# A change to a kernel

A Trainium2 kernel in Tile. Each change is traced through the code before it is run; then its result is given, and at the end why.

## The inputs

From the reference program:

~~~python
D_MODEL = 1024
BATCH = 1
SEQ = 512
DEPTH = 1
CTX_LEN = 256
GRID_W = 64
CONV_W = 1024
CONV_K = 31
LRU_W = 1024
LRU_HEADS = 16
LRU_HD = LRU_W // LRU_HEADS
LRU_CONV_K = 4
LRU_PAD = ((LRU_CONV_K - 1) // 2, LRU_CONV_K // 2)
LRU_C = 8.0
FFN_W = 2560
FFN_K = 3
N_MOD = 6
EPS = 1e-6
IN_W = 2 * CONV_W + 2 * LRU_W + 2 * D_MODEL
SPLIT_IN = (2 * CONV_W, 2 * CONV_W + LRU_W, 2 * CONV_W + 2 * LRU_W)
kernel_name = 'hybrid_conformer_rglru_prefix_dit'
_drawn_inputs = setup_inputs
def setup_inputs(seed: int = 0) -> dict:
    key = jax.random.key(seed)
    ks = jax.random.split(key, 32)
    def nrm(k, shape, scale):
        return jax.random.normal(k, shape, jnp.float32) * scale
    def gain(k, shape):
        return 1.0 + 0.05 * jax.random.normal(k, shape, jnp.float32)
    u = jax.random.uniform(ks[21], (DEPTH, 2, LRU_W), jnp.float32, minval=0.9, maxval=0.999)
    a = u ** (1.0 / LRU_C)
    lam = jnp.log(a) - jnp.log1p(-a)
    return {
        'x': nrm(ks[0], (BATCH, SEQ, D_MODEL), 1.0),
        'c': nrm(ks[1], (BATCH, D_MODEL), 1.0),
        'ctx': nrm(ks[2], (BATCH, CTX_LEN, D_MODEL), 1.0),
        'c_ctx': nrm(ks[3], (D_MODEL,), 1.0),
        'w_ada': nrm(ks[4], (DEPTH, D_MODEL, N_MOD * D_MODEL), 0.5 * D_MODEL ** -0.5),
        'b_ada': nrm(ks[5], (DEPTH, N_MOD * D_MODEL), 0.02),
        'g_pre_mix': gain(ks[6], (DEPTH, D_MODEL)),
        'g_post_mix': gain(ks[7], (DEPTH, D_MODEL)),
        'g_pre_ffn': gain(ks[8], (DEPTH, D_MODEL)),
        'g_post_ffn': gain(ks[9], (DEPTH, D_MODEL)),
        'w_in': nrm(ks[10], (DEPTH, D_MODEL, IN_W), D_MODEL ** -0.5),
        'dw_conv': nrm(ks[11], (DEPTH, CONV_K, CONV_W), CONV_K ** -0.5),
        'ln_conv_g': gain(ks[12], (DEPTH, CONV_W)),
        'ln_conv_b': nrm(ks[13], (DEPTH, CONV_W), 0.02),
        'w_proj_conv': nrm(ks[14], (DEPTH, CONV_W, D_MODEL), CONV_W ** -0.5),
        'lru_conv_w': nrm(ks[15], (DEPTH, LRU_CONV_K, LRU_W), LRU_CONV_K ** -0.5),
        'lru_conv_b': nrm(ks[16], (DEPTH, LRU_W), 0.02),
        'w_rgate': nrm(ks[17], (DEPTH, 2, LRU_HEADS, LRU_HD, LRU_HD), LRU_HD ** -0.5),
        'b_rgate': nrm(ks[18], (DEPTH, 2, LRU_W), 0.02),
        'w_igate': nrm(ks[19], (DEPTH, 2, LRU_HEADS, LRU_HD, LRU_HD), LRU_HD ** -0.5),
        'b_igate': nrm(ks[20], (DEPTH, 2, LRU_W), 0.02),
        'lru_lambda': lam,
        'w_proj_lru': nrm(ks[22], (DEPTH, LRU_W, D_MODEL), LRU_W ** -0.5),
        'w_out': nrm(ks[23], (DEPTH, D_MODEL, D_MODEL), D_MODEL ** -0.5),
        'w_up': nrm(ks[24], (DEPTH, D_MODEL, 2 * FFN_W), D_MODEL ** -0.5),
        'dw_ffn': nrm(ks[25], (DEPTH, FFN_K, FFN_K, 2 * FFN_W), 1.0 / FFN_K),
        'w_down': nrm(ks[26], (DEPTH, FFN_W, D_MODEL), FFN_W ** -0.5),
    }
def setup_inputs(seed=0):
    import zlib
    import numpy as np
    out = dict(_drawn_inputs(seed))
    spreads = {}
    factors = {'g_pre_mix': 3.248,
     'g_post_mix': 3.648,
     'g_pre_ffn': 2.975,
     'g_post_ffn': 3.782,
     'ln_conv_g': 24.687,
     'ln_conv_b': 59.267,
     'lru_conv_b': 2.753,
     'b_rgate': 26.615,
     'b_igate': 23.385}
    for name, (base, spread) in spreads.items():
        noise = np.random.default_rng([zlib.crc32(name.encode()), seed]).standard_normal(out[name].shape)
        drawn = base * np.exp(spread * noise) if base else spread * noise
        out[name] = __import__('jax').numpy.asarray(drawn.astype(out[name].dtype))
    for name, factor in factors.items():
        out[name] = (out[name] * factor).astype(out[name].dtype)
    return out
~~~

## The kernel

This version passes the check below. Parts that the changes do not touch are left out, as marked.

~~~python
from contextlib import ExitStack
import concourse.bass as bass
import concourse.tile as tile
from concourse import mybir
from concourse._compat import with_exitstack
from concourse.masks import make_identity
F32 = mybir.dt.float32
F32R = mybir.dt.float32r
AF = mybir.ActivationFunctionType
ALU = mybir.AluOpType
PSUM = bass.MemoryType.PSUM
D = 1024
NB = 8
T = 512
TC = 256
TA = T + TC
FW = 20
GW = 64
GH = T // GW
EPS = 1e-6
_COLS = [("b_ada", 48), ("g_pre_mix", 8), ("g_post_mix", 8), ("g_pre_ffn", 8), ("g_post_ffn", 8),
         ("ln_g", 8), ("ln_b", 8), ("lru_b", 8), ("b_r", 16), ("b_i", 16), ("lam", 16), ("c", 8), ("c_ctx", 8),
         ("lru_w", 32), ("dw31", 248), ("dw9", 360)]
_OFF = {}
_n = 0
for _name, _w in _COLS:
    _OFF[_name] = (_n, _w)
    _n += _w
NP = _n
@with_exitstack
def backbone_kernel(es: ExitStack, tc: tile.TileContext, x, ctxt, par, wadq, wada, win, wgate, wpc, wpl, wout,
                    wup, wdn, out):
    nc = tc.nc
    V, S, G, PE = nc.vector, nc.scalar, nc.gpsimd, nc.tensor
    es.enter_context(tc.manual_schedule())
    const = es.enter_context(tc.tile_pool(name="const", bufs=1))
    ring = es.enter_context(tc.tile_pool(name="ring", bufs=1))
    tmp = es.enter_context(tc.tile_pool(name="tmp", bufs=4))
    st = es.enter_context(tc.tile_pool(name="st", bufs=4))
    pa = es.enter_context(tc.tile_pool(name="pa", bufs=1))
    pd = es.enter_context(tc.tile_pool(name="pd", bufs=1))
    es_g = ExitStack()
    pg = es_g.enter_context(tc.tile_pool(name="pg", bufs=1))
    ps_cv = es.enter_context(tc.tile_pool(name="ps_cv", bufs=2, space=PSUM))
    ps_mm = es.enter_context(tc.tile_pool(name="ps_mm", bufs=2, space=PSUM))
    P = const.tile([128, NP], F32, name="P")
    nc.sync.dma_start(out=P, in_=par)
    def col(name, i=0, n=None):
        o, w = _OFF[name]
        return P[:, o + i:o + (w if n is None else i + n)]
    idn = const.tile([128, 128], F32, name="idn")
    make_identity(nc, idn)
    ones = const.tile([128, 128], F32, name="ones")
    G.memset(ones, 1.0)
    mones = const.tile([128, 128], F32, name="mones")
    G.memset(mones, 1.0 / D)
    def flat(t):
        return t.rearrange("p a b -> p (a b)") if len(t.shape) == 3 else t
    def mm2(name):
        return ps_mm.tile([128, 1024], F32, tag="mm2", name=name)
    def mm1(name):
        return ps_mm.tile([128, 512], F32, tag="mm1", name=name)
    turn = [0]
    def mm_any(name):
        turn[0] += 1
        return mm1(name) if turn[0] % 2 else mm2(name)[:, 0:512]
    def cv_tile(name):
        return ps_cv.tile([128, 512], F32, tag="cv", name=name)
    def t_tile(name):
        return tmp.tile([128, 512], F32, tag="t", name=name)
    seq, index, raws, ready, pos = [], {}, {}, {}, {"dma": 0, "cvt": 0}
    def queue(key, src, shape, dst=None, raw=False, eng=G):
        index[key] = len(seq)
        seq.append((src, shape, dst, raw, eng))
    def dma_to(i):
        while pos["dma"] < min(len(seq), i + 1):
            n = pos["dma"]
            src, shape = seq[n][:2]
            if n < 5:
                raws[n] = pq.tile([128] + shape, F32, tag="wa", bufs=10, name="raw")
            else:
                raws[n] = ring.tile([128] + shape, F32, tag="raw", bufs=3, name="raw")
            nc.sync.dma_start(out=raws[n], in_=src)
            pos["dma"] += 1
    def cvt_to(i):
        while pos["cvt"] < min(len(seq), i + 1):
            n = pos["cvt"]
            dma_to(n)
            _, shape, dst, raw, eng = seq[n]
            if raw:
                ready[n] = raws.pop(n)
            else:
                if dst is None:
                    hl = (ring.tile([128] + shape, F32R, tag="whi", bufs=4, name="whi"),
                          ring.tile([128] + shape, F32R, tag="wlo", bufs=4, name="wlo"))
                else:
                    hl = dst()
                t = raws.pop(n)
                S.activation(out=flat(hl[0]), in_=flat(t), func=AF.Copy)
                eng.tensor_sub(flat(hl[1]), flat(t), flat(hl[0]))
                ready[n] = hl
            pos["cvt"] += 1
    def W(key, look=2, ahead=2):
        i = index[key]
        cvt_to(i + look)
        dma_to(i + look + ahead)
        return ready[i]
    def mm3(o, lh, ll, rh, rl, first, last):
        PE.matmul(o, lh, rh, start=first, stop=False)
        PE.matmul(o, lh, rl, start=False, stop=False)
        PE.matmul(o, ll, rh, start=False, stop=last)
    def split(src, hi, lo, eng=None):
        S.activation(out=hi, in_=src, func=AF.Copy)
        (eng or V).tensor_sub(lo, src, hi)
    def block(ps, w, rh, rl, ks=range(NB)):
        hi, lo = w
        for k in ks:
            mm3(ps, hi[:, k, :], lo[:, k, :], rh[:, k, :], rl[:, k, :], k == 0, k == NB - 1)
    def rstd_of(ss, name):
        sd = st.tile([128, 1], F32, tag="sd", name="sd" + name)
        S.activation(out=sd, in_=ss, func=AF.Sqrt, scale=1.0 / D, bias=EPS)
        r = st.tile([128, 1], F32, tag="rs", name="rs" + name)
        V.reciprocal(r, sd)
        return r
    es_r = ExitStack()
    ph = es_r.enter_context(tc.tile_pool(name="ph", bufs=1, side="right", reuse_waits="tile"))
    es_q = ExitStack()
    pq = es_q.enter_context(tc.tile_pool(name="pq", bufs=1, side="right", reuse_waits="tile"))
    xs = pg.tile([128, 4, D], F32, tag="g", name="xs")
    xnT = pd.tile([128, NB, T], F32, tag="d", name="xnT")
    Ahi = pa.tile([128, NB, T], F32R, name="Ahi")
    Alo = pa.tile([128, NB, T], F32R, name="Alo")
    chi = ph.tile([128, NB, TC], F32R, name="chi")
    clo = ph.tile([128, NB, TC], F32R, name="clo")
    w0h = ph.tile([128, NB, 128], F32R, name="w0h")
    w0l = ph.tile([128, NB, 128], F32R, name="w0l")
    wb = [NB, 128]
    queue(("xr", 0), win[16], wb, lambda: (w0h, w0l))
    queue(("g", 0), win[8], wb)
    queue(("v", 0), win[0], wb)
    queue(("g", 1), win[9], wb, eng=V)
    queue(("v", 1), win[1], wb)
# ... lines 143 to 171 left out
    def norm_a(src_rows, slot, junk):
        nc.sync.dma_start(out=slot, in_=src_rows)
        ss = st.tile([128, 1], F32, tag="ss", name="ss")
        S.activation(out=junk, in_=slot, func=AF.Square, accum_out=ss)
        r = rstd_of(ss, "x")
        V.tensor_scalar(out=slot, in0=slot, scalar1=r, scalar2=None, op0=ALU.mult)
    def norm_b(slot, dst):
        for h in range(2):
            ps = cv_tile("tp_ps")
            for k in range(4):
                PE.transpose(ps[:, 128 * k:128 * k + 128], slot[:, 512 * h + 128 * k:512 * h + 128 * k + 128], idn)
            V.tensor_copy(dst[:, 4 * h:4 * h + 4, :], ps.rearrange("p (k t) -> p k t", k=4))
    sT = const.tile([128, NB, 32], F32, name="sT")
    G.memset(sT, 0.0)
    for v, nm in ((0, "c"), (1, "c_ctx")):
        S.activation(out=sT[:, :, v:v + 1], in_=col(nm).unsqueeze(2), func=AF.Silu)
    xrp = []
    for i in range(2):
        t = ph.tile([128, 773], F32, name=f"xrp{i}")
        G.memset(t, 0.0)
        xrp.append(t)
    for t in range(5):
        if t < 4:
            norm_a(x[128 * t:128 * t + 128, :], xs[:, t, :], flat(Alo[:, 2 * t:2 * t + 2, :]))
        if t:
            norm_b(xs[:, t - 1, :], xnT[:, :, 128 * t - 128:128 * t])
    adl = const.tile([128, 48], F32, name="adl")
    adc = const.tile([128, 16], F32, name="adc")
    ggb = const.tile([128, D], F32, name="ggb")
    gsl = const.tile([128, 8], F32, name="gsl")
    gsc = const.tile([128, 8], F32, name="gsc")
    wq = {}
    def ada_load(q):
        for k2 in range(4):
            wq[q, k2] = pq.tile([128, 2, 512], F32, tag="wa", bufs=10, name="wa")
            nc.sync.dma_start(out=wq[q, k2], in_=wadq[q, :, 2 * k2:2 * k2 + 2, :])
    adp = {}
    def ada_mm(q):
        adp[q] = big = cv_tile("ada_ps")
        acc = big[:, 0:128]
        for k2 in range(4):
            w = wq[q, k2]
            for k in range(2):
                for j in range(4):
                    PE.matmul(acc[32 * j:32 * j + 32, :], sT[:, 2 * k2 + k, :], w[:, k, 128 * j:128 * j + 128],
                              start=k2 == 0 and k == 0, stop=k2 == 3 and k == 1)
        adp[q] = big, t_tile("R")
        V.tensor_copy(adp[q][1][:, 0:128], acc)
    def ada_h(q):
        big, R = adp[q]
        tp = big[:, 128:256]
        PE.transpose(tp, R[:, 0:128], idn)
        tv = tp.rearrange("p (m j v) -> p m j v", m=2, j=2)
        for v, dst, gs in ((0, adl, gsl), (1, adc, gsc)):
            V.tensor_add(dst[:, 0:16].rearrange("p (m b) -> p m b", m=2)[:, :, 2 * q:2 * q + 2], tv[:, :, :, v],
                         col("b_ada", 0, 16).rearrange("p (m b) -> p m b", m=2)[:, :, 2 * q:2 * q + 2])
            V.scalar_tensor_tensor(out=gs[:, 2 * q:2 * q + 2], in0=dst[:, 8 + 2 * q:10 + 2 * q], scalar=1.0,
                                   in1=col("g_pre_mix", 2 * q, 2), op0=ALU.add, op1=ALU.mult)
            if v == 0:
                hs = []
                for k in (2 * q, 2 * q + 1):
                    h = t_tile("h")
                    V.tensor_scalar(out=h, in0=xnT[:, k, :], scalar1=gsl[:, k:k + 1], scalar2=adl[:, k:k + 1],
                                    op0=ALU.mult, op1=ALU.add)
                    hs.append(h)
                for k, h in zip((2 * q, 2 * q + 1), hs):
                    split(h, Ahi[:, k, :], Alo[:, k, :])
    def ada_step(k, w, acc):
        s = sT[:, k, 0:1]
        if k == 0:
            V.tensor_scalar(out=acc, in0=w, scalar1=s, scalar2=None, op0=ALU.mult)
        else:
            V.scalar_tensor_tensor(out=acc, in0=w, scalar=s, in1=acc, op0=ALU.mult, op1=ALU.add)
    def ada_cols(m, acc, big=None):
        big = cv_tile("ada_cp") if big is None else big
        for j in range(4):
            PE.matmul(big[32 * j:32 * j + 32, 0:256], ones[:, 0:32], acc[:, 256 * j:256 * j + 256], start=True, stop=True)
        R = t_tile("R2")
        V.tensor_copy(R[:, 0:256], big[:, 0:256])
        def rest():
            tp = big[:, 256:512]
            for q in range(2):
                PE.transpose(tp[:, 128 * q:128 * q + 128], R[:, 128 * q:128 * q + 128], idn)
            V.tensor_add(adl[:, 8 * m:8 * m + 8].rearrange("p (j q) -> p j q", q=2),
                         tp.rearrange("p (q j v) -> p j q v", q=2, j=4)[:, :, :, 0],
                         col("b_ada", 8 * m, 8).rearrange("p (j q) -> p j q", q=2))
        return rest
    def ada_rows(m, gain, dst, big=None):
        cl = adl[:, 8 * m:8 * m + 8]
        V.tensor_mul(cl, cl, col(gain))
# ... lines 262 to 265 left out
        def rest(ns=(0, 1)):
            for n in ns:
                ps = cv_tile("row_ps") if big is None else big
                PE.matmul(ps, ones, dg[n], start=True, stop=True)
                S.activation(out=dst[:, 512 * n:512 * n + 512], in_=ps, func=AF.Copy)
        return rest
    glu = pg.tile([128, NB, T + 30], F32, tag="g", name="glu")
    G.memset(glu[:, :, 0:15], 0.0)
    G.memset(glu[:, :, T + 15:T + 30], 0.0)
    n_glu = [0]
    def gate_act(ps):
        t = t_tile("tg")
        S.activation(out=t, in_=ps, func=AF.Tanh, scale=0.5)
        return t
    def gate_mul(t, ps, dst):
        V.scalar_tensor_tensor(out=dst, in0=t, scalar=1.0, in1=ps, op0=ALU.add, op1=ALU.mult)
    def glu_mul(t, ps, b):
        gate_mul(t, ps, glu[:, b, 15:15 + T])
        n_glu[0] = b + 1
    psA, psC = mm2("xr_ps"), mm2("vg_ps")
    psB = [mm1("g_ps"), mm1("v_ps")]
    first = [(("xr", 0), psA[:, 0:512]), (("g", 0), psB[0]), (("v", 0), psB[1]),
             (("g", 1), psC[:, 512:1024]), (("v", 1), psC[:, 0:512])]
    def firsts(bl, qs):
        for q in qs:
            for n in bl:
                key, ps = first[n]
                block(ps, ready[index[key]], Ahi, Alo, (2 * q, 2 * q + 1))
    def decay_rates():
        lam, e, w, z2 = col("lam"), P[:, _OFF["c"][0]:_OFF["c"][0] + 16], nshalf, shalf
        S.activation(out=e, in_=lam, func=AF.Abs)
        S.activation(out=e, in_=e, func=AF.Exp, scale=-1.0)
        G.tensor_scalar(out=w, in0=e, scalar1=2.0, scalar2=None, op0=ALU.add)
        V.reciprocal(w, w)
        G.tensor_mul(w, w, e)
        G.tensor_mul(z2, w, w)
        terms = [1.0 / (2 * i + 1) for i in range(9)]
        G.tensor_scalar(out=y, in0=z2, scalar1=terms[8], scalar2=terms[7], op0=ALU.mult, op1=ALU.add)
        for i in range(6, -1, -1):
            G.tensor_mul(y, y, z2)
            G.tensor_scalar(out=y, in0=y, scalar1=terms[i], scalar2=None, op0=ALU.add)
        G.tensor_mul(y, y, w)
        G.tensor_scalar(out=e, in0=lam, scalar1=-0.5, scalar2=0.0, op0=ALU.mult, op1=ALU.max)
        G.tensor_add(y, y, e)
        G.tensor_scalar(out=shalf, in0=y, scalar1=8.0, scalar2=None, op0=ALU.mult)
        G.tensor_scalar(out=nshalf, in0=y, scalar1=-8.0, scalar2=None, op0=ALU.mult)
        V.tensor_scalar(out=hb, in0=hb, scalar1=0.5, scalar2=None, op0=ALU.mult)
        V.tensor_scalar(out=col("dw31"), in0=col("dw31"), scalar1=0.5, scalar2=None, op0=ALU.mult)
    shalf = const.tile([128, 16], F32, name="shalf")
    nshalf = const.tile([128, 16], F32, name="nshalf")
    y = const.tile([128, 16], F32, name="y")
    hb = P[:, _OFF["b_r"][0]:_OFF["b_r"][0] + 32]
    ada_load(0)
    dma_to(1)
    ada_load(1)
    dma_to(4)
    ada_load(2)
    ada_load(3)
    dma_to(7)
    cvt_to(1)
    ada_mm(0)
    ada_h(0)
    firsts((0, 1), (0,))
    cvt_to(4)
    ada_mm(1)
    ada_h(1)
    firsts((2, 3, 4), (0,))
    firsts((0, 1), (1,))
    ada_mm(2)
    firsts((2,), (1,))
    ada_h(2)
    firsts((3, 4), (1,))
    ada_mm(3)
    firsts((0,), (2,))
    ada_h(3)
    xc_tok = [pq.tile([128, D], F32, tag="wa", bufs=10, name="xc_tok") for _ in range(2)]
    for t in range(2):
        norm_a(ctxt[128 * t:128 * t + 128, :], xc_tok[t], flat(clo[:, 4 * t:4 * t + 4, :]))
    wa = [pq.tile([128, D], F32, tag="wa", bufs=10, name="wa2") for _ in range(NB)]
    for k in range(NB):
        nc.sync.dma_start(out=wa[k], in_=wada[0, :, k, :])
    firsts((1, 2, 3, 4), (2,))
    tps = {}
    for t in range(2):
        tps[0, t] = cv_tile("tc_ps")
        for k in range(4):
            PE.transpose(tps[0, t][:, 128 * k:128 * k + 128], xc_tok[t][:, 128 * k:128 * k + 128], idn)
    firsts((1, 2), (3,))
    for g in range(2):
        if g:
            for t in range(2):
                tps[1, t] = cv_tile("tc_ps")
                for k in range(4):
                    PE.transpose(tps[1, t][:, 128 * k:128 * k + 128], xc_tok[t][:, 512 + 128 * k:640 + 128 * k], idn)
            firsts((0, 3, 4), (3,))
        for p in range(2):
            h = t_tile("h").rearrange("p (a t) -> p a t", a=2)
            for a in range(2):
                for t in range(2):
                    k = 4 * g + 2 * p + a
                    S.activation(out=h[:, a, 128 * t:128 * t + 128],
                                 in_=tps[g, t][:, 256 * p + 128 * a:256 * p + 128 * a + 128], func=AF.Identity,
                                 scale=gsc[:, k:k + 1], bias=adc[:, k:k + 1])
            k = 4 * g + 2 * p
            split(h, chi[:, k:k + 2, :], clo[:, k:k + 2, :])
            ada_step(k // 2, wa[k // 2], ggb)
        if g == 0:
            cvt_to(5)
            tb = gate_act(psB[0])
            decay_rates()
    cvt_to(7)
    for k in range(4, NB):
        ada_step(k, wa[k], ggb)
    tcc = gate_act(psC[:, 512:1024])
    block(psA[:, T:TA], ready[0], chi, clo)
    glu_mul(tb, psB[1], 0)
# ... lines 382 to 387 left out
    pl = es_r.enter_context(tc.tile_pool(name="pl", bufs=2, side="right", reuse_waits="tile"))
    lacc = [None]
    def conv31():
        for b0 in range(0, NB, 2):
# ... lines 392 to 408 left out
            if b0 == 2:
                lacc[0] = st.tile([128, T], F32, tag="lnacc", bufs=1, name="lnsum")
# ... lines 411 to 414 left out
    def ln_add(b0):
        for b in (b0, b0 + 1):
            G.tensor_add(lacc[0], lacc[0], glu[:, b, 0:T])
    n_off = 12
    off = {"k": 0}
    def offload(n):
        for _ in range(min(n, 2 * n_off - off["k"])):
            k, b = 30 - off["k"] // 2, 6 + off["k"] % 2
            sc = col("dw31", 31 * b + k, 1)
            a = off["acc"][:, 512 * b - 3072:512 * b - 2560]
            o = a if k == 30 else off["prod"][:, 512 * b - 3072:512 * b - 2560]
            S.activation(out=o, in_=glu[:, b, k:k + T], func=AF.Copy, scale=sc)
            if k != 30:
                G.tensor_add(a, a, o)
            off["k"] += 1
    rec = pd.tile([128, NB, T], F32, tag="d", name="rec")
    filler = conv31()
    def fill(n):
        for _ in range(n):
            if not next(filler, False):
                return
    xcs, lru, was = {}, {}, {}
    def xr_post(b, ps, n=1):
        pad = xrp[b % 2]
        S.activation(out=pad[:, 1:1 + T], in_=ps[:, 0:T], func=AF.Copy)
        S.activation(out=pad[:, 515:515 + TC], in_=ps[:, T:TA], func=AF.Copy)
        lw = [col("lru_w", 4 * b + k, 1) for k in range(4)]
        xw = pl.tile([128, 770], F32, tag="xw", bufs=1, name="xw")
        S.activation(out=xw, in_=pad[:, 0:770], func=AF.Identity, scale=lw[0], bias=col("lru_b", b, 1))
# ... lines 444 to 446 left out
        xc = pl.tile([128, TA], F32, tag="xc", name="xc")
        V.scalar_tensor_tensor(out=xc[:, 0:T], in0=pad[:, 3:3 + T], scalar=lw[3], in1=xw[:, 0:T],
                               op0=ALU.mult, op1=ALU.add)
        V.scalar_tensor_tensor(out=xc[:, T:TA], in0=pad[:, 517:517 + TC], scalar=lw[3], in1=xw[:, 514:770],
                               op0=ALU.mult, op1=ALU.add)
        xcs[b] = xc
    def xc_split(b):
        xh = pl.tile([128, TA], F32R, tag="xh", bufs=1, name="xh")
        xl = pl.tile([128, TA], F32R, tag="xl", bufs=1, name="xl")
        split(xcs[b], xh, xl, G)
        xcs[b] = (xcs[b], xh, xl)
    def gates(b, d):
        _, xh, xl = xcs[b]
        gh, gl = ready[index["gate", b]]
        for q in range(2):
            ps = mm2("gate_ps")
            for a0, a1 in ((0, T), (T, TA)):
                mm3(ps[:, a0:a1], gh[:, 2 * d + q, :], gl[:, 2 * d + q, :], xh[:, a0:a1], xl[:, a0:a1], True, True)
            lru[b, d, q] = ps
    def gates_act(b, d):
        i = 8 * d + b
        for q in range(2):
            t = pl.tile([128, TA], F32, tag=f"tg{q}", name=f"tg{q}")
            S.activation(out=t, in_=lru[b, d, q][:, 0:TA], func=AF.Tanh, scale=0.5, bias=hb[:, 16 * q + i:16 * q + i + 1])
            lru[b, d, q] = t
        tr, ti = lru[b, d, 0], lru[b, d, 1]
        a = pl.tile([128, TA], F32, tag="a", name="a")
        S.activation(out=a, in_=tr, func=AF.Exp, scale=nshalf[:, i:i + 1], bias=nshalf[:, i:i + 1])
        S.activation(out=tr, in_=tr, func=AF.Tanh, scale=shalf[:, i:i + 1], bias=shalf[:, i:i + 1])
        e2 = pl.tile([128, TA], F32, tag="e2", name="e2")
        (V if b == 7 else G).tensor_mul(e2, a, a)
        lru[b, d] = (a, e2)
    def gates_dve(b, d):
        tr, ti = lru[b, d, 0], lru[b, d, 1]
        a, e2 = lru[b, d]
        V.scalar_tensor_tensor(out=ti, in0=ti, scalar=1.0, in1=xcs[b][0], op0=ALU.add, op1=ALU.mult)
        fill(1)
        V.scalar_tensor_tensor(out=e2, in0=e2, scalar=1.0, in1=tr, op0=ALU.add, op1=ALU.mult)
    def scans_act(b):
        for d in range(2):
            e2 = lru[b, d][1]
            S.activation(out=e2, in_=e2, func=AF.Sqrt, scale=0.25)
    def scans(b):
        u = []
        for d in range(2):
            (V if b == 7 else (V, G)[d]).tensor_mul(lru[b, d, 1], lru[b, d, 1], lru[b, d][1])
            u.append(lru[b, d, 1])
        av = [lru[b, d][0] for d in range(2)]
        hf, hb = lru[b, 0, 0], lru[b, 1, 0]
        V.tensor_tensor_scan(hf[:, T:TA], av[0][:, T:TA], u[0][:, T:TA], 0.0, ALU.mult, ALU.add)
        V.tensor_tensor_scan(rec[:, b, :], av[0][:, 0:T], u[0][:, 0:T], hf[:, TA - 1:TA], ALU.mult, ALU.add)
        V.tensor_tensor_scan(hb[:, TA - 1::-1], av[1][:, TA - 1::-1], u[1][:, TA - 1::-1], 0.0, ALU.mult, ALU.add)
        (V if b == 7 else G).tensor_add(rec[:, b, :], rec[:, b, :], hb[:, 0:T])
    gts = {}
    def gt_block(b):
        gts[b] = mm2("gt_ps")[:, 0:512] if b in (4, 5) else mm1("gt_ps")
        block(gts[b], W(("gt", b)), Ahi, Alo)
    def gt_act(b):
        t = t_tile("ge") if b < 4 else sa[:, b, :]
        S.activation(out=t, in_=gts[b], func=AF.Gelu_apprx_tanh)
        gts[b] = t
    def gt_post(bs, eng=G):
        for b in bs:
            V.tensor_mul(gts[b], gts[b], rec[:, b, :])
        for b in bs:
            split(gts[b], rgh[:, b, :], rgl[:, b, :], eng)
# ... lines 513 to 515 left out
    for b in range(1, NB):
# ... lines 517 to 545 left out
        if 2 <= b <= 5:
            for k in (2 * b - 4, 2 * b - 3):
                was[k] = pl.tile([128, D], F32, tag="wa", name="wa")
# ... lines 549 to 571 left out
    scans_act(NB - 2)
    gates(7, 0)
# ... lines 574 to 591 left out
    pw1 = es_o.enter_context(tc.tile_pool(name="pw1", bufs=1, side="right", reuse_waits="tile"))
    es_s = ExitStack()
    prs = es_s.enter_context(tc.tile_pool(name="prs", bufs=1, side="right", reuse_waits="tile"))
    psa = es_s.enter_context(tc.tile_pool(name="psa", bufs=1, side="right", reuse_waits="tile"))
    rgh = prs.tile([128, NB, T], F32R, tag="h", name="rgh")
    rgl = prs.tile([128, NB, T], F32R, tag="l", name="rgl")
    off["acc"] = pw1.tile([128, D], F32, tag="wo2h", name="off_acc")
    off["prod"] = pw1.tile([128, D], F32, tag="wo2l", name="off_prod")
    sa = psa.tile([128, NB, T], F32, name="sa")
# ... lines 601 to 611 left out
    yb = pd.tile([128, NB, T], F32, tag="d", name="yb")
    turn[0] = 1
    for b in range(NB):
        psg, ps = mm_any("gb_ps"), mm_any("yb_ps")
# ... lines 616 to 623 left out
    gs2 = const.tile([128, 8], F32, name="gs2")
    gap = {}
    def ga_mm(b, ks=range(NB)):
        if b not in gap:
            gap[b] = mm_any("ga_ps"), W(("ga", b))
        block(*gap[b], Ahi, Alo, ks)
    def ga_act(b):
        S.activation(out=sa[:, b, :], in_=gap[b][0], func=AF.Tanh, scale=0.5)
    def ada_dma(k):
        was[k] = pw1.tile([128, D], F32, tag=f"wo{k // 2 % 2}{'hl'[k % 2]}", name="wa")
        nc.sync.dma_start(out=was[k], in_=wada[2, :, k, :])
    def ada4(ks):
        for k in ks:
            ada_step(k, was[k], ggb)
            if k < 4:
                ada_dma(k + 4)
# ... lines 640 to 648 left out
    PE.matmul(mean, mones, lacc[0], start=True, stop=True)
    ga_mm(3, range(4, NB))
    ga_act(3)
    ga_mm(4)
    ga_mm(5, range(4))
    sq = prs.tile([128, NB, T], F32, tag="l", name="sq")
    for b in range(NB):
        u = glu[:, b, 0:T]
        V.tensor_sub(u, u, mean)
        S.activation(out=sq[:, b, :], in_=u, func=AF.Square)
        if b in (3, 5):
# ... lines 660 to 664 left out
    big = cv_tile("var")
# ... lines 666 to 669 left out
    rv = st.tile([128, 4], F32, tag="rv", bufs=1, name="rv")
    S.activation(out=rv, in_=big[:, 0:4], func=AF.Sqrt, bias=EPS)
# ... lines 672 to 674 left out
        V.tensor_scalar(out=dg[:, 128 * t:128 * t + 128], in0=idn, scalar1=rv[:, t:t + 1], scalar2=None, op0=ALU.mult)
    rl = cv_tile("rstd")
    PE.matmul(rl, ones, dg, start=True, stop=True)
    ga_mm(5, range(6, NB))
    ada4(range(2, 4))
    ga_mm(6)
    slh = prs.tile([128, NB, T], F32R, tag="h", name="slh")
    sll = prs.tile([128, NB, T], F32R, tag="l", name="sll")
    def ln_lo(b):
        V.tensor_sub(sll[:, b, :], glu[:, b, 0:T], slh[:, b, :])
# ... lines 685 to 687 left out
        S.activation(out=u, in_=u, func=AF.Silu, scale=col("ln_g", b, 1), bias=col("ln_b", b, 1))
        S.activation(out=slh[:, b, :], in_=u, func=AF.Copy)
# ... lines 690 to 698 left out
    for b in range(4, NB):
        ga_act(b)
    wog = pg.tile([128, 4, D], F32R, tag="g", name="wog")
    def wo_dst(k):
        if k < 3:
            return (pw1.tile([128, D], F32R, tag=f"wo{k}h", name=f"wo{k}h"),
                    pw1.tile([128, D], F32R, tag=f"wo{k}l", name=f"wo{k}l"))
        if k < 5:
            return wog[:, 2 * k - 6, :], wog[:, 2 * k - 5, :]
        if k < 6:
            return (ring.tile([128, D], F32R, tag="whi", bufs=4, name="whi"),
                    ring.tile([128, D], F32R, tag="wlo", bufs=4, name="wlo"))
        return pw2.tile([128, D], F32R, name=f"wo{k}h"), pw2.tile([128, D], F32R, name=f"wo{k}l")
    def ya_post(b, ps):
        t = t_tile("mm")
        V.scalar_tensor_tensor(out=t, in0=sa[:, b, :], scalar=1.0, in1=ps, op0=ALU.add, op1=ALU.mult)
        V.tensor_add(t, t, yb[:, b, :])
        split(t, Ahi[:, b, :], Alo[:, b, :])
    for b in range(NB):
        ps = mm_any("ya_ps")
# ... lines 719 to 732 left out
    pw2 = es_2.enter_context(tc.tile_pool(name="pw2", bufs=1, side="right", reuse_waits="tile"))
    px = es_2.enter_context(tc.tile_pool(name="px", bufs=2, side="right", reuse_waits="tile"))
    cvt_to(index["wo", 7])
    x2 = pd.tile([128, 4, D], F32, tag="d", name="x2")
    nc.sync.dma_start(out=x2, in_=x.rearrange("(t p) d -> p t d", p=128))
    xns = {}
    def proj(t):
        sl = slice(128 * t, 128 * t + 128)
        ps = mm2("y_ps")
        for k in range(NB):
            wh, wl = ready[index["wo", k]]
            for n in range(2):
                ns = slice(512 * n, 512 * n + 512)
                mm3(ps[:, ns], Ahi[:, k, sl], Alo[:, k, sl], wh[:, ns], wl[:, ns], k == 0, k == NB - 1)
        return ps
    def norm2(t, ps):
        jk = px.tile([128, D], F32, tag="jk", bufs=1, name="jk")
        xw = px.tile([128, D], F32, tag="xw", name="xw2")
        ss = st.tile([128, 1], F32, tag="ss", name="ssy")
        S.activation(out=jk, in_=ps, func=AF.Square, scale=0.5, accum_out=ss)
        V.scalar_tensor_tensor(out=xw, in0=ps, scalar=0.5, in1=ggb, op0=ALU.mult, op1=ALU.mult)
        r = rstd_of(ss, "y")
        V.scalar_tensor_tensor(out=x2[:, t, :], in0=xw, scalar=r, in1=x2[:, t, :], op0=ALU.mult, op1=ALU.add)
        ss = st.tile([128, 1], F32, tag="ss", name="ssx2")
        S.activation(out=jk, in_=x2[:, t, :], func=AF.Square, accum_out=ss)
        r = rstd_of(ss, "h")
        V.tensor_scalar(out=xw, in0=x2[:, t, :], scalar1=r, scalar2=None, op0=ALU.mult)
        xns[t] = xw
    def h2(t):
        sl = slice(128 * t, 128 * t + 128)
        for h in range(2):
            hf = px.tile([128, 4, 128], F32, tag="hf", name="hf")
# ... lines 765 to 781 left out
        ps = proj(t)
# ... lines 783 to 792 left out
    ps = mm2("up_ps")
    for s in range(2):
        ups[1, s] = ps[:, 512 * s:512 * s + 512]
    def up_half(i, s, sl):
        block(ups[i, s][:, sl], ready[index["up", i, s]], Ahi[:, :, sl], Alo[:, :, sl])
# ... lines 798 to 804 left out
    pz = es.enter_context(tc.tile_pool(name="pz", bufs=1, side="right", reuse_waits="tile"))
    zall = pz.tile([128, 4, GH + 2, GW + 2], F32, tag="z", name="zall")
    G.memset(zall[:, :, 0:GH + 2:GH + 1, :], 0.0)
    G.memset(zall[:, :, 1:GH + 1, 0:GW + 2:GW + 1], 0.0)
    zp = [zall[:, i] for i in range(4)]
    def down(i, w, dst, tbs, first, last):
        hi, lo = w
        for t in tbs:
            sl = slice(128 * t, 128 * t + 128)
            mm3(dst[t], ach[:, i, sl], acl[:, i, sl], hi[:, i % 2, :], lo[:, i % 2, :], first, last)
    def down1(i):
        down(i, W(("dn", i // 2)), dn, range(4), i == 0, i == FW - 1)
    zz, cc, fo = {}, {}, {}
    def up_post(i, s, ps):
        z = zp[(2 * i + s) % 4]
        S.activation(out=z[:, 1:1 + GH, 1:1 + GW], in_=ps.rearrange("p (r c) -> p r c", c=GW), func=AF.Copy)
        c = pz.tile([128, GH, GW], F32, tag="cc", bufs=2, name="cc")
        S.activation(out=c, in_=ps.rearrange("p (r c) -> p r c", c=GW), func=AF.Copy,
                     scale=col("dw9", 9 * (i + FW * (1 - s)) + 4, 1))
        zz[i, s], cc[i, s] = z, c
    def act_silu(i):
        S.activation(out=fo[i, 0], in_=fo[i, 0], func=AF.Silu)
    def act_mul(i):
        V.tensor_mul(fo[i, 0], fo[i, 0], fo[i, 1])
        S.activation(out=ach[:, i, :], in_=fo[i, 0], func=AF.Copy)
    def act_lo(i):
        V.tensor_sub(acl[:, i, :], fo[i, 0], ach[:, i, :])
    def conv9(i, hooks):
        cv = [cv_tile("cv9").rearrange("p (r c) -> p r c", c=GW) for _ in range(2)]
        for n, k in enumerate((0, 1, 2, 3, 5, 6, 7, 8)):
            for s in range(2):
                o = cv[s]
                if n == 7:
                    fo[i, s] = t_tile("fo")
                    o = fo[i, s].rearrange("p (r c) -> p r c", c=GW)
                V.scalar_tensor_tensor(out=o, in0=zz[i, s][:, k // 3:k // 3 + GH, k % 3:k % 3 + GW],
                                       scalar=col("dw9", 9 * (i + FW * (1 - s)) + k, 1),
                                       in1=cc[i, s] if n == 0 else cv[s], op0=ALU.mult, op1=ALU.add)
            if n in hooks:
                hooks[n]()
# ... lines 845 to 849 left out
    pact = es.enter_context(tc.tile_pool(name="pact", bufs=1, side="right", reuse_waits="tile"))
    ach = pact.tile([128, FW, T], F32R, name="ach")
    acl = pact.tile([128, FW, T], F32R, name="acl")
    def w2_dst(j):
        if 2 <= j <= 5:
            o = 2 * (j - 2)
            return Ahi[:, o:o + 2, :], Alo[:, o:o + 2, :]
        w2 = pz.tile([128, 4, 512], F32R, tag="z", name="w2")
        return w2[:, 0:2, :], w2[:, 2:4, :]
    for j in range(12):
        queue(("d2", j), wdn[1, j % 10], [2, 512], (lambda j=j: w2_dst(j)) if 2 <= j <= 6 else None)
    def ada5(h):
        n = slice(512 * (h % 2), 512 * (h % 2) + 512)
        ada_step(h // 2, was[5], ggb[:, n])
    def ada5_dma(h):
        n = slice(512 * (h % 2), 512 * (h % 2) + 512)
        was[5] = st.tile([128, 512], F32, tag="lnacc", bufs=1, name="wa")
        nc.sync.dma_start(out=was[5], in_=wada[3, :, h // 2, n])
    conv9(0, {})
    for i in range(1, FW):
# ... lines 870 to 877 left out
        else:
            for s in range(2):
                ps = mm1("up_ps")
                block(ps, W(("up", i, s), 3), Ahi, Alo)
                up_post(i, s, ps)
# ... lines 883 to 885 left out
        conv9(i, {0: lambda: ada5(i - 3) if 3 <= i < 19 else None, 1: lambda: act_mul(i - 1), 3: lambda: act_lo(i - 1)})
# ... lines 887 to 889 left out
        if i >= 3 and i % 2:
            down1(i - 3)
            down1(i - 2)
# ... lines 893 to 898 left out
    def d2_step(j, tbs, ends):
        hi, lo = ready[index["d2", j]]
        for i in range(2):
            n = 2 * (j % 10) + i
            for t in tbs:
                sl = slice(128 * t, 128 * t + 128)
                mm3(d2[t], ach[:, n, sl], acl[:, n, sl], hi[:, i, :], lo[:, i, :],
                    j == ends[t][0] and i == 0, j == ends[t][1] and i == 1)
    def final_n(t, n):
        if n == 0:
            fin[t] = st.tile([128, 2], F32, tag="ss2", name="ssf"), []
        jk = pz.tile([128, 512], F32, tag="cc", bufs=2, name="jk")
        ps = (dn[t], d2[t])[n]
        S.activation(out=jk, in_=ps, func=AF.Square, accum_out=fin[t][0][:, n:n + 1])
        if n == 0:
            V.tensor_scalar(out=fin[t][0][:, 0:1], in0=fin[t][0][:, 0:1], scalar1=1.0 / D, scalar2=EPS,
                            op0=ALU.mult, op1=ALU.add)
        o = t_tile("o")
        V.tensor_mul(o, ps, ggb[:, 512 * n:512 * n + 512])
        fin[t][1].append(o)
    def final(t):
        ss, os = fin[t]
        sd = st.tile([128, 1], F32, tag="sd", name="sdf")
        S.activation(out=sd, in_=ss[:, 1:2], func=AF.Sqrt, scale=1.0 / D, bias=ss[:, 0:1])
        r = st.tile([128, 1], F32, tag="rs", name="rsf")
        V.reciprocal(r, sd)
        for n, o in enumerate(os):
            ns = slice(512 * n, 512 * n + 512)
            V.scalar_tensor_tensor(out=o, in0=o, scalar=r, in1=x2[:, t, ns], op0=ALU.mult, op1=ALU.add)
            nc.sync.dma_start(out=out[128 * t:128 * t + 128, ns], in_=o)
# ... lines 929 to 963 left out
    def vec(a):
        return a.reshape(-1, 128).T
    def taps(a):
        k = a.shape[0]
        return a.reshape(k, -1, 128).transpose(2, 1, 0).reshape(128, -1)
    def blocks(w):
        n = w.shape[1] // 128
        return w.reshape(NB, 128, n, 128).transpose(2, 1, 0, 3)
# ... lines 972 to 976 left out
           "dw9": taps(g["dw_ffn"][0].reshape(9, -1))}
    par = np.concatenate([src[n] for n, _ in _COLS], axis=1)
# ... lines 979 to 992 left out
_OUTS = [((T, D), "float32")]
def kernel(**inputs):
# ... lines 995 to 1001 left out
    for name, a in _layout(inputs).items():
        arrays[f"in_{name}_dram"] = a
        args.append(nc.dram_tensor(f"in_{name}_dram", a.shape, _mybir.dt.from_np(a.dtype), kind="ExternalInput").ap())
    for i, (shape, dtype) in enumerate(_OUTS):
        dt = _mybir.dt.from_np(_np.dtype(dtype))
        args.append(nc.dram_tensor(f"out_{i}_dram", shape, dt, kind="ExternalOutput").ap())
# ... lines 1008 to 1012 left out
~~~

## The check

Each version is built for the chip and then run in the instruction-level simulator with its race detector on. The run must end, and the outputs must be finite and agree with the reference within bounds. A version can fail by a data race, a semaphore race, a deadlock, NaN or inf, wrong values, a read of memory that it has not written, or a refusal by the build. The simulator fills memory that was never written with NaN and refuses most reads of bytes that still belong to an earlier tile. Tile gives a tile its slot at its first write; tiles of one tag take their slots in the order in which the code first writes them, while other ready work may be reordered; a deadlock over slots is found when the kernel is built.

## Change 1, to the kernel above

~~~diff
--- before.py
+++ after.py
@@ -16,6 +16,8 @@
 TA = T + TC
 FW = 20
 GW = 64
+NPOOL = 20
+HK = (1, 2)
 GH = T // GW
 EPS = 1e-6
 _COLS = [("b_ada", 48), ("g_pre_mix", 8), ("g_post_mix", 8), ("g_pre_ffn", 8), ("g_post_ffn", 8),
@@ -44,7 +46,8 @@
     ps_cv = es.enter_context(tc.tile_pool(name="ps_cv", bufs=2, space=PSUM))
     ps_mm = es.enter_context(tc.tile_pool(name="ps_mm", bufs=2, space=PSUM))
     P = const.tile([128, NP], F32, name="P")
-    nc.sync.dma_start(out=P, in_=par)
+    NS = _OFF["lru_w"][0]
+    nc.sync.dma_start(out=P[:, 0:NS], in_=par[:, 0:NS])
     def col(name, i=0, n=None):
         o, w = _OFF[name]
         return P[:, o + i:o + (w if n is None else i + n)]
@@ -180,7 +183,11 @@
             ps = cv_tile("tp_ps")
             for k in range(4):
                 PE.transpose(ps[:, 128 * k:128 * k + 128], slot[:, 512 * h + 128 * k:512 * h + 128 * k + 128], idn)
-            V.tensor_copy(dst[:, 4 * h:4 * h + 4, :], ps.rearrange("p (k t) -> p k t", k=4))
+            o, i = dst[:, 4 * h:4 * h + 4, :], ps.rearrange("p (k t) -> p k t", k=4)
+            if h:
+                S.activation(out=o, in_=i, func=AF.Copy)
+            else:
+                V.tensor_copy(o, i)
     sT = const.tile([128, NB, 32], F32, name="sT")
     G.memset(sT, 0.0)
     for v, nm in ((0, "c"), (1, "c_ctx")):
@@ -190,11 +197,6 @@
         t = ph.tile([128, 773], F32, name=f"xrp{i}")
         G.memset(t, 0.0)
         xrp.append(t)
-    for t in range(5):
-        if t < 4:
-            norm_a(x[128 * t:128 * t + 128, :], xs[:, t, :], flat(Alo[:, 2 * t:2 * t + 2, :]))
-        if t:
-            norm_b(xs[:, t - 1, :], xnT[:, :, 128 * t - 128:128 * t])
     adl = const.tile([128, 48], F32, name="adl")
     adc = const.tile([128, 16], F32, name="adc")
     ggb = const.tile([128, D], F32, name="ggb")
@@ -206,15 +208,19 @@
             wq[q, k2] = pq.tile([128, 2, 512], F32, tag="wa", bufs=10, name="wa")
             nc.sync.dma_start(out=wq[q, k2], in_=wadq[q, :, 2 * k2:2 * k2 + 2, :])
     adp = {}
-    def ada_mm(q):
-        adp[q] = big = cv_tile("ada_ps")
+    def ada_mm(q, k2s=range(4)):
+        if q not in adp:
+            adp[q] = cv_tile("ada_ps") if q else mm1("ada_ps")
+        big = adp[q]
         acc = big[:, 0:128]
-        for k2 in range(4):
+        for k2 in k2s:
             w = wq[q, k2]
             for k in range(2):
                 for j in range(4):
                     PE.matmul(acc[32 * j:32 * j + 32, :], sT[:, 2 * k2 + k, :], w[:, k, 128 * j:128 * j + 128],
                               start=k2 == 0 and k == 0, stop=k2 == 3 and k == 1)
+        if 3 not in k2s:
+            return
         adp[q] = big, t_tile("R")
         V.tensor_copy(adp[q][1][:, 0:128], acc)
     def ada_h(q):
@@ -282,6 +288,12 @@
     def glu_mul(t, ps, b):
         gate_mul(t, ps, glu[:, b, 15:15 + T])
         n_glu[0] = b + 1
+    for t in range(4):
+        norm_a(x[128 * t:128 * t + 128, :], xs[:, t, :], flat(Alo[:, 2 * t:2 * t + 2, :]))
+    ada_load(0)
+    for t in range(4):
+        norm_b(xs[:, t, :], xnT[:, :, 128 * t:128 * t + 128])
+        ada_mm(0, (t,))
     psA, psC = mm2("xr_ps"), mm2("vg_ps")
     psB = [mm1("g_ps"), mm1("v_ps")]
     first = [(("xr", 0), psA[:, 0:512]), (("g", 0), psB[0]), (("v", 0), psB[1]),
@@ -315,15 +327,14 @@
     nshalf = const.tile([128, 16], F32, name="nshalf")
     y = const.tile([128, 16], F32, name="y")
     hb = P[:, _OFF["b_r"][0]:_OFF["b_r"][0] + 32]
-    ada_load(0)
     dma_to(1)
+    nc.sync.dma_start(out=P[:, NS:], in_=par[:, NS:])
     ada_load(1)
     dma_to(4)
     ada_load(2)
     ada_load(3)
     dma_to(7)
     cvt_to(1)
-    ada_mm(0)
     ada_h(0)
     firsts((0, 1), (0,))
     cvt_to(4)
@@ -463,12 +474,19 @@
             for a0, a1 in ((0, T), (T, TA)):
                 mm3(ps[:, a0:a1], gh[:, 2 * d + q, :], gl[:, 2 * d + q, :], xh[:, a0:a1], xl[:, a0:a1], True, True)
             lru[b, d, q] = ps
-    def gates_act(b, d):
+    def gates_tanh(b, d):
         i = 8 * d + b
         for q in range(2):
-            t = pl.tile([128, TA], F32, tag=f"tg{q}", name=f"tg{q}")
+            if (b, d) == (7, 0):
+                t = pl.tile([128, D], F32, tag="wa", name="tg")[:, 0:TA]
+            else:
+                t = pl.tile([128, TA], F32, tag=f"tg{q}", name=f"tg{q}")
             S.activation(out=t, in_=lru[b, d, q][:, 0:TA], func=AF.Tanh, scale=0.5, bias=hb[:, 16 * q + i:16 * q + i + 1])
             lru[b, d, q] = t
+    def gates_act(b, d):
+        if (b, d) != (7, 0):
+            gates_tanh(b, d)
+        i = 8 * d + b
         tr, ti = lru[b, d, 0], lru[b, d, 1]
         a = pl.tile([128, TA], F32, tag="a", name="a")
         S.activation(out=a, in_=tr, func=AF.Exp, scale=nshalf[:, i:i + 1], bias=nshalf[:, i:i + 1])
@@ -569,8 +587,9 @@
     W(("gate", 7), 2)
     gt_act(0)
     gt_act(1)
+    gates(7, 0)
+    gates_tanh(7, 0)
     scans_act(NB - 2)
-    gates(7, 0)
     scans(NB - 2)
     gt_block(2)
     gates_act(7, 0)
@@ -623,9 +642,9 @@
         offload(2)
     gs2 = const.tile([128, 8], F32, name="gs2")
     gap = {}
-    def ga_mm(b, ks=range(NB)):
+    def ga_mm(b, ks=range(NB), look=2):
         if b not in gap:
-            gap[b] = mm_any("ga_ps"), W(("ga", b))
+            gap[b] = mm_any("ga_ps"), W(("ga", b), look)
         block(*gap[b], Ahi, Alo, ks)
     def ga_act(b):
         S.activation(out=sa[:, b, :], in_=gap[b][0], func=AF.Tanh, scale=0.5)
@@ -648,20 +667,22 @@
     mean = cv_tile("mean")
     PE.matmul(mean, mones, lacc[0], start=True, stop=True)
     ga_mm(3, range(4, NB))
-    ga_act(3)
-    ga_mm(4)
-    ga_mm(5, range(4))
+    ga_mm(4, look=1)
+    ga_mm(5, range(4), look=0)
     sq = prs.tile([128, NB, T], F32, tag="l", name="sq")
     for b in range(NB):
         u = glu[:, b, 0:T]
         V.tensor_sub(u, u, mean)
         S.activation(out=sq[:, b, :], in_=u, func=AF.Square)
+        if b == 3:
+            ga_act(3)
         if b in (3, 5):
             G.tensor_add(sq[:, 1, :], sq[:, 1, :], sq[:, b, :])
         if b > 2 and b % 2:
             V.tensor_add(sq[:, 0, :], sq[:, 0, :], sq[:, b - 1, :])
     V.tensor_add(sq[:, 1, :], sq[:, 1, :], sq[:, 7, :])
     ada4(range(0, 2))
+    cvt_to(index["ga", 6])
     big = cv_tile("var")
     for t in range(4):
         for i in range(2):
@@ -677,7 +698,9 @@
     PE.matmul(rl, ones, dg, start=True, stop=True)
     ga_mm(5, range(6, NB))
     ada4(range(2, 4))
-    ga_mm(6)
+    ga_mm(6, look=1)
+    ga_act(4)
+    ga_act(5)
     slh = prs.tile([128, NB, T], F32R, tag="h", name="slh")
     sll = prs.tile([128, NB, T], F32R, tag="l", name="sll")
     def ln_lo(b):
@@ -696,7 +719,7 @@
     ln_lo(6)
     ln_lo(7)
     ada4(range(4, NB))
-    for b in range(4, NB):
+    for b in (6, 7):
         ga_act(b)
     wog = pg.tile([128, 4, D], F32R, tag="g", name="wog")
     def wo_dst(k):
@@ -828,19 +851,23 @@
         V.tensor_mul(fo[i, 0], fo[i, 0], fo[i, 1])
         S.activation(out=ach[:, i, :], in_=fo[i, 0], func=AF.Copy)
     def act_lo(i):
-        V.tensor_sub(acl[:, i, :], fo[i, 0], ach[:, i, :])
+        (G if i < NPOOL else V).tensor_sub(acl[:, i, :], fo[i, 0], ach[:, i, :])
     def conv9(i, hooks):
         cv = [cv_tile("cv9").rearrange("p (r c) -> p r c", c=GW) for _ in range(2)]
-        for n, k in enumerate((0, 1, 2, 3, 5, 6, 7, 8)):
-            for s in range(2):
-                o = cv[s]
-                if n == 7:
-                    fo[i, s] = t_tile("fo")
-                    o = fo[i, s].rearrange("p (r c) -> p r c", c=GW)
-                V.scalar_tensor_tensor(out=o, in0=zz[i, s][:, k // 3:k // 3 + GH, k % 3:k % 3 + GW],
-                                       scalar=col("dw9", 9 * (i + FW * (1 - s)) + k, 1),
-                                       in1=cc[i, s] if n == 0 else cv[s], op0=ALU.mult, op1=ALU.add)
-            if n in hooks:
+        ks = (0, 1, 2, 3, 5, 6, 7, 8)
+        order = [(n, s) for n in range(8) for s in range(2)]
+        if i == 0:
+            order.sort(key=lambda e: (e[0] > 3, e[1] if e[0] < 4 else e[0]))
+        for n, s in order:
+            k = ks[n]
+            o = cv[s]
+            if n == 7:
+                fo[i, s] = t_tile("fo")
+                o = fo[i, s].rearrange("p (r c) -> p r c", c=GW)
+            V.scalar_tensor_tensor(out=o, in0=zz[i, s][:, k // 3:k // 3 + GH, k % 3:k % 3 + GW],
+                                   scalar=col("dw9", 9 * (i + FW * (1 - s)) + k, 1),
+                                   in1=cc[i, s] if n == 0 else cv[s], op0=ALU.mult, op1=ALU.add)
+            if s == 1 and n in hooks:
                 hooks[n]()
     for s in range(2):
         up_half(0, s, hi_t)
@@ -865,6 +892,10 @@
         n = slice(512 * (h % 2), 512 * (h % 2) + 512)
         was[5] = st.tile([128, 512], F32, tag="lnacc", bufs=1, name="wa")
         nc.sync.dma_start(out=was[5], in_=wada[3, :, h // 2, n])
+    def up_full(i, s):
+        ps = mm1("up_ps")
+        block(ps, W(("up", i, s), 2 if i % 2 == 0 and s == 0 and i > 2 else 3), Ahi, Alo)
+        up_post(i, s, ps)
     conv9(0, {})
     for i in range(1, FW):
         if 3 <= i < 19:
@@ -876,20 +907,21 @@
                 up_post(1, s, ups[1, s])
             cvt_to(index["up", 3, 1])
         else:
-            for s in range(2):
-                ps = mm1("up_ps")
-                block(ps, W(("up", i, s), 3), Ahi, Alo)
-                up_post(i, s, ps)
+            for s in range(1 if i - 1 in HK else 0, 2):
+                up_full(i, s)
+                if i == 4 and s == (1 if 3 in HK else 0):
+                    down1(1)
         if i == FW - 1:
             cvt_to(index["d2", 2])
         act_silu(i - 1)
-        conv9(i, {0: lambda: ada5(i - 3) if 3 <= i < 19 else None, 1: lambda: act_mul(i - 1), 3: lambda: act_lo(i - 1)})
+        conv9(i, {0: lambda: up_full(i + 1, 0) if i in HK else ada5(i - 3) if 3 <= i < 19 else None, 1: lambda: act_mul(i - 1), 3: lambda: act_lo(i - 1)})
         if i == 3:
             dna, dnb = mm2("dna"), mm2("dnb")
             dn = [dna[:, 0:512], dna[:, 512:1024], dnb[:, 0:512], dnb[:, 512:1024]]
         if i >= 3 and i % 2:
             down1(i - 3)
-            down1(i - 2)
+            if i > 3:
+                down1(i - 2)
     cvt_to(index["d2", 5])
     act_silu(FW - 1)
     act_mul(FW - 1)
~~~

### Trace

**Step 1. The hunks, in order.**
- Constants: `NPOOL = 20`, `HK = (1, 2)`.
- Load of `P`: only columns `0:NS` at first.
- `norm_b`: the `h = 1` copy out of the `cv` PSUM tile moves to ScalarE.
- The five-trip normalisation loop, which writes `xs` (pool `pg`, tag `g`), is removed from its early place.
- `ada_mm`: takes `k2s`; for `q = 0` the accumulator is an `mm1` tile.
- After `glu_mul`: four `norm_a`, `ada_load(0)`, then `norm_b` alternating with `ada_mm(0, (t,))`.
- Second DMA for `P[:, NS:]`; the old `ada_load(0)` and `ada_mm(0)` are removed.
- `gates_tanh` is split off; pair (7, 0) uses tag `wa` of pool `pl`.
- `gates(7, 0)` and `gates_tanh(7, 0)` move before `scans_act(6)`.
- `ga_mm` gains `look`; `ga_act(3)`, `(4)`, `(5)` move; `cvt_to(index["ga", 6])` is added.
- `act_lo` moves to GpSimd; `conv9(0)` is reordered.
- `up_full` is new and is called from hook 0 for `i` = 1, 2; `down1(1)` moves to `i = 4`.

**Step 2. The split load of `P`.** `NS` = 48 + 4·8 + 3·8 + 3·16 + 2·8 = 168, and `NP` = 168 + 32 + 248 + 360 = 808. Is anything read before it is loaded? The early Silu reads `c` and `c_ctx` (columns 152 to 167), and `ada_h` reads `b_ada` and `g_pre_mix`, all below 168. The first printed reader above 168 is the `dw31` scaling in `decay_rates`, called long after `nc.sync.dma_start(out=P[:, NS:], ...)`. Both ranges are written before use.

**Step 3. Tag `g` of pool `pg`.** The pool is opened with `tc.tile_pool(name="pg", bufs=1)`, so tag `g` has one slot. Two tiles matter here:
- `xs = pg.tile([128, 4, D], F32, tag="g", name="xs")`
- `glu = pg.tile([128, NB, T + 30], F32, tag="g", name="glu")`, followed at once by `G.memset(glu[:, :, 0:15], 0.0)` and `G.memset(glu[:, :, T + 15:T + 30], 0.0)`.

Before the change, the first write of `xs` was the DMA `nc.sync.dma_start(out=slot, in_=src_rows)` in `norm_a`, in the loop placed ahead of `adl`. That came before the `glu` lines. The slot went to `xs`, was released after the last transpose of `norm_b`, and passed to `glu`.

After the change, that loop is gone. The new loop stands below `def glu_mul`, which stands below the two memsets. No printed line writes `xs` earlier; lines 143 to 171 are left out. The order of first writes on tag `g` is now `glu` (memset), then `xs` (DMA at `t = 0`).

**Step 4. Following that order.** A tile gets its slot at its first write, and tiles of one tag are first written in code order, so `glu` takes the only slot. The DMA into `xs[:, 0, :]` needs `glu` released, which requires every access of `glu` to finish. Can they finish without `xs`?
- `glu_mul(tb, psB[1], 0)` writes `glu[:, 0, 15:527]` from `psB[1]`.
- `psB[1]` is filled by `block(ps, ..., Ahi, Alo, ...)` in `firsts`.
- `Ahi` and `Alo` are written by `split(h, Ahi[:, k, :], Alo[:, k, :])` in `ada_h`, with `h` computed from `xnT[:, k, :]`.
- `xnT` is written in `norm_b` from `PE.transpose(..., slot[...], idn)`, where `slot` is `xs[:, t, :]`.

So the write of `xs` waits for the release of `glu`, and the release of `glu` waits on data derived from `xs`. The cycle holds on every schedule, since reordering of other ready work does not change the order within one tag. It is a deadlock over a slot, found at build.

**Step 5. `ada_mm(0)` in four pieces.** Call `t = 0` creates the `mm1` tile and issues `start=True` once for each `j`, on partitions 0–31, 32–63, 64–95 and 96–127. The Trainium skill, PSUM — Partial Sum Buffer, states that groups in different quadrants of one bank are independent. The transposes in between go to `cv` tiles, in other banks. Call `t = 3` sets `stop` and turns `adp[0]` into the pair that `ada_h(0)` unpacks. Tag `mm1` has two slots: `ada_ps`, then `g_ps`; `v_ps` is first written in `firsts((2, 3, 4), (0,))`, after `ada_h(0)` has read `ada_ps` for the last time. Tag `wa` of `pq` is written 4 + 2 + 4 = 10 times before any reuse, matching `bufs=10`.

**Step 6. `norm_b` on two engines.** `h = 0` and `h = 1` take separate `cv` tiles, so VectorE and ScalarE read different banks. The ScalarE copy reads fp32 PSUM and writes fp32 SBUF, a legal pair.

**Step 7. Pair (7, 0).** The two Tanh outputs take `[128, 1024]` tiles of tag `wa`, two slots, sliced to 768 columns. They follow `was[6]` and `was[7]`, whose readers are in left-out lines. `gates_act(7, 0)` skips the Tanh and finds SBUF tiles in `lru[7, 0, q]`. Only `scans_act(6)` is overtaken, and it touches `e2` alone.

**Step 8. The `ga` blocks.** `mm_any` alternates `mm1` and `mm2`: blocks 3, 5, 7 share one tag and 4, 6 the other, two slots each. Block 7 needs block 3 released, and `ga_act(3)` runs at `b == 3` of the `sq` loop, earlier. `ga_act(5)` follows `ga_mm(5, range(6, NB))`, which carries the last `k`. A smaller `look` converts later, and `cvt_to(i + look)` still covers entry `i` itself at `look = 0`.

**Step 9. The FFN loop.**
- `i = 1`: hook 0 fires after `(0, 1)`, when both `cc[1, s]` have been read. `up_full(2, 0)` writes `zp[0]`, last read by `conv9(0)`, while `conv9(1)` reads `zp[2]` and `zp[3]`.
- `i = 2`: only `s = 1` runs, into `zp[1]`; the hook writes `zp[6 % 4 = 2]`, free since `conv9(1)`.
- `i = 3`: `s = 1`, `ada5(0)`, `down1(0)` with `first` set.
- `i = 4`: `down1(1)` after `s = 0`, reading `acl[:, 1, :]` from `act_lo(1)` in `conv9(2)`.
- `i = 5` gives 2 and 3; `i = 19` gives 16 and 17.

The order of the weight queue is left out, so the `whi` ring count cannot be formed. `act_lo` has only SBUF operands, which GpSimd may touch. The stable sort for `i = 0` gives `n` = 0..3 for `s = 0`, the same for `s = 1`, then pairs; each chain keeps its tap order.

**Step 10. Weighing.** Steps 2 and 5 to 9 show no fault in the printed lines. Steps 3 and 4 show one that is certain and met first: moving the normalisation below the memsets gives the single `g` slot to `glu`, whose release depends on `xs`. The forecast is a deadlock over that slot, reported when the kernel is built.

Verdict before the run: it deadlocks (chance of passing: 10 in 100).

### Result

The version deadlocked.

~~~text
DeadlockException: Deadlock detected!
Tile xs_101 (needed by I-125, InstDMACopy from kernel.py::176) is waiting for a slot of tag 'g' of pool 'pg' (bufs=1); all of that tag's slots are held by glu_122.
If the tiles on a line above must be live at the same time, raise bufs= for their tag or give some of them another tag.
  line 1040, in kernel: with _tile.TileContext(nc) as tc:
~~~

## Trying a fix

Steps 3 and 4 found it: I-125, the `norm_a` DMA at `kernel.py::176`, needs `xs_101`, while `glu_122` holds tag `g` of `pg` (`bufs=1`). The repair must restore the order `xs` then `glu`, so the allocation and memsets move below the normalisation loop.

~~~diff
--- before.py
+++ after.py
@@ -276,7 +276,4 @@
                 S.activation(out=dst[:, 512 * n:512 * n + 512], in_=ps, func=AF.Copy)
         return rest
-    glu = pg.tile([128, NB, T + 30], F32, tag="g", name="glu")
-    G.memset(glu[:, :, 0:15], 0.0)
-    G.memset(glu[:, :, T + 15:T + 30], 0.0)
     n_glu = [0]
     def gate_act(ps):
@@ -295,4 +292,7 @@
         norm_b(xs[:, t, :], xnT[:, :, 128 * t:128 * t + 128])
         ada_mm(0, (t,))
+    glu = pg.tile([128, NB, T + 30], F32, tag="g", name="glu")
+    G.memset(glu[:, :, 0:15], 0.0)
+    G.memset(glu[:, :, T + 15:T + 30], 0.0)
     psA, psC = mm2("xr_ps"), mm2("vg_ps")
     psB = [mm1("g_ps"), mm1("v_ps")]
~~~

The memsets now wait only for the accesses of `xs`, which end with the transposes in `norm_b`; none needs `glu`. `glu_mul` reads the name only when called, after the assignment. No tile is added, so space totals stay. The remaining risk is a fault hidden by this one: the order of the `ga` and `up` weights in the `whi` ring, or readers of `was[6]` and `was[7]` in left-out lines. A pass is more likely than not. Chance of passing: 82 in 100.

The patched version passed the check.

The pass bears out the cause and shows that no second fault stops the build or the simulated run; the patched version was not run on a chip. The patch cures the fault and keeps the rest of the change. The border memsets wait for the release of `xs`, as they did before the change. "must restore the order" is too strong: the message also offers `bufs=` or another tag, though neither's space was tested. The forecast's `was` and ring risks rested on left-out lines.

## Why change 1 failed

The code gives tag `g` one slot. The rule comes from the description of the check: a tile gets its slot at its first write, and tiles of one tag are first written in code order. Before the change, the normalisation loop stood above the `glu` lines, so `xs` had the slot first, and no access of `xs` needed `glu`.

On a chip. The build stops while the instructions are being ordered, so no program exists and nothing reaches a chip.

The trace in hindsight. Steps 3 and 4 decided it, and they hold. One sentence of step 7 is false: `scans_act(6)` is the only call overtaken by `gates(7, 0)`, but the two Tanh activations used to run inside `gates_act(7, 0)`, so `gates_tanh(7, 0)` also overtakes `scans(6)` and `gt_block(2)`. This has no bearing on the deadlock. The message settles the doubt in step 3: lines 143 to 171 do not give `xs` the slot earlier. Step 7 rested on left-out readers of `was[6]` and `was[7]`, step 8 on left-out `ga_mm` calls for the tag parity, and step 9 on the partly left-out weight queue. The failing version did not get past the build. The patched version keeps those hunks and passed, so they brought no fault that the check found, though no run tested one of them alone.

To carry over. When a block of code is moved and it holds the first write of a tile whose tag has fewer slots than tiles, list the first writes of every tile of that tag in the new code order, border memsets included. Then check that each tile whose slot a later tile needs can be released without any instruction that waits for that later tile.
